# A change to a kernel

A Trainium2 kernel in raw Bass. Each change is traced through the code before it is run; then its result is given, and at the end why.

## The inputs

From the reference program:

~~~python
D_MODEL = 1024
BATCH = 1
SEQ = 256
DEPTH = 2
DEC_BATCH = 8
DEC_SEQ = 1
PAST_LEN = 2048
PAGE_SIZE = 128
D_MIX = D_MODEL
W_A = D_MIX // 2
RG_BLOCKS = 8
RG_BW = W_A // RG_BLOCKS
CONV_W = 4
RG_C = 8.0
W_B = D_MIX - W_A
HG_HEADS = 4
HG_DK = W_B // HG_HEADS
HG_DV = W_B // HG_HEADS
HK = HG_HEADS * HG_DK
HG_CHUNK = 64
D_IN = 2 * W_A + 2 * HK + 2 * W_B
D_FF = ((8 * D_MODEL // 3 + 255) // 256) * 256
N_EXPERTS = 8
TOP_K = 2
N_DENSE = (DEPTH + 1) // 2
N_MOE = DEPTH // 2
EPS = 1e-6
kernel_name = "hymba_style_rglru_hgrn2_moe_adaln_decode"
F32 = jnp.float32
_drawn_inputs = setup_inputs
def setup_inputs(seed: int = 0) -> dict:
    key = jax.random.key(seed)
    ks = iter(jax.random.split(key, 40))
    def nrm(shape, scale=1.0):
        return jax.random.normal(next(ks), shape, F32) * scale
    u = jax.random.uniform(next(ks), (DEPTH, W_A), F32, minval=0.9, maxval=0.999)
    s = u ** (1.0 / RG_C)
    rg_lambda = jnp.log(s) - jnp.log1p(-s)
    return {
        "x_prompt": nrm((BATCH, SEQ, D_MODEL)),
        "x_sample": nrm((DEC_BATCH, DEC_SEQ, D_MODEL)),
        "c_prompt": nrm((BATCH, D_MODEL)),
        "c_sample": nrm((DEC_BATCH, D_MODEL)),
        "state_rglru_h": nrm((DEPTH, DEC_BATCH, W_A)),
        "state_rglru_conv": nrm((DEPTH, DEC_BATCH, CONV_W - 1, W_A)),
        "state_hgrn": nrm((DEPTH, DEC_BATCH, HG_HEADS, HG_DK, HG_DV), 0.5),
        "mod_w": nrm((DEPTH, D_MODEL, 6 * D_MODEL), 0.5 * D_MODEL ** -0.5),
        "mod_b": nrm((DEPTH, 6 * D_MODEL), 0.02),
        "norm1_g": 1.0 + nrm((DEPTH, D_MODEL), 0.02),
        "norm2_g": 1.0 + nrm((DEPTH, D_MODEL), 0.02),
        "w_in": nrm((DEPTH, D_MODEL, D_IN), D_MODEL ** -0.5),
        "conv_w": nrm((DEPTH, CONV_W, W_A), CONV_W ** -0.5),
        "conv_b": nrm((DEPTH, W_A), 0.02),
        "rg_wa": nrm((DEPTH, RG_BLOCKS, RG_BW, RG_BW), RG_BW ** -0.5),
        "rg_ba": nrm((DEPTH, W_A), 0.02),
        "rg_wx": nrm((DEPTH, RG_BLOCKS, RG_BW, RG_BW), RG_BW ** -0.5),
        "rg_bx": nrm((DEPTH, W_A), 0.02),
        "rg_lambda": rg_lambda,
        "rg_out_g": 1.0 + nrm((DEPTH, W_A), 0.02),
        "hg_lb_logits": nrm((DEPTH, HK), 0.1),
        "hg_norm_g": 1.0 + nrm((DEPTH, W_B), 0.02),
        "w_out": nrm((DEPTH, D_MIX, D_MODEL), D_MIX ** -0.5),
        "ffn_w1": nrm((N_DENSE, D_MODEL, D_FF), D_MODEL ** -0.5),
        "ffn_w3": nrm((N_DENSE, D_MODEL, D_FF), D_MODEL ** -0.5),
        "ffn_w2": nrm((N_DENSE, D_FF, D_MODEL), D_FF ** -0.5),
        "router_w": nrm((N_MOE, D_MODEL, N_EXPERTS), D_MODEL ** -0.5),
        "moe_w1": nrm((N_MOE, N_EXPERTS, D_MODEL, D_FF), D_MODEL ** -0.5),
        "moe_w3": nrm((N_MOE, N_EXPERTS, D_MODEL, D_FF), D_MODEL ** -0.5),
        "moe_w2": nrm((N_MOE, N_EXPERTS, D_FF, D_MODEL), D_FF ** -0.5),
        "final_g": 1.0 + nrm((D_MODEL,), 0.02),
    }
def setup_inputs(seed=0):
    import zlib
    import numpy as np
    out = dict(_drawn_inputs(seed))
    spreads = {}
    factors = {'norm1_g': 2.754,
     'norm2_g': 4.389,
     'rg_ba': 8.0,
     'rg_bx': 6.847,
     'rg_out_g': 23.43,
     'hg_norm_g': 8.0,
     'final_g': 7.749}
    for name, (base, spread) in spreads.items():
        noise = np.random.default_rng([zlib.crc32(name.encode()), seed]).standard_normal(out[name].shape)
        drawn = base * np.exp(spread * noise) if base else spread * noise
        out[name] = __import__('jax').numpy.asarray(drawn.astype(out[name].dtype))
    for name, factor in factors.items():
        out[name] = (out[name] * factor).astype(out[name].dtype)
    return out
~~~

## The kernel

This version passes the check below. Parts that the changes do not touch are left out, as marked.

~~~python
import concourse.bass as bass
from concourse import mybir
from contextlib import ExitStack
D = 1024
T = 256
NS = 8
N = T + NS
P = 128
KC = D // P
L = 2
WA = 512
AC = WA // P
H = 4
U = 3072 // P
F = 2816
FC = F // P
NE = 8
CW = 4
EPS = 1e-6
COND = 1 + NS
LOT = 128
MAXLOTS = NE + 2 * N // (LOT + 1)
G = F // 256
R = 9
SLAB = 2048
LEVELS = 8
def trunk(nc, a, o):
# ... lines 28 to 34 left out
    with ctx:
        def sb(name, shape, dt=fp32):
            return ctx.enter_context(nc.sbuf_tensor(name, shape, dt))
        def sem(name):
            return ctx.enter_context(nc.semaphore(name))
# ... lines 40 to 63 stand in the diff
        cond = sb("cond", [P, KC, COND])
        lb = sb("lb", [P, L, H])
        omlb = sb("omlb", [P, L, H])
        coef = sb("coef", [P, L, AC])
        sm = sb("sm", [P, 16, 16])
        iota = sb("iota", [P, P])
        outc = sb("outc", [P, 80])
        outr = [sb(f"outr{l}", [80, P]) for l in range(L)]
        eps = sb("eps", [P, 1])
        ridx = sb("ridx", [P, 3, NE], u32)
# ... lines 74 to 84 stand in the diff
        acc = uT[:, 3 * D:3 * D + KC * N].rearrange("p (c n) -> p c n", n=N)
        rt = uT[:, 5184:5184 + 24 * 3 * NE].rearrange("p (n t e) -> p n t e", t=3, e=NE)
        W4 = H * N
        def lot(i):
            return ar[:, i * W4:(i + 1) * W4].rearrange("p (h n) -> p h n", n=N)
        xc, rg, ig, ag, mu, gt, g2 = (lot(i) for i in range(7))
        LD = [ar[:, 1024 * i:1024 * (i + 1)] for i in range(2)]
        LW = [ar[:, 2048 + 1024 * i:3072 + 1024 * i] for i in range(2)]
# ... lines 93 to 99 stand in the diff
        sel = ar[:, 3072:3456].rearrange("p (t j) -> p t j", j=LOT)
        gat = ar[:, 3456:3840].rearrange("p (t j) -> p t j", j=LOT)
        gatT = ar[:, 3840:3840 + N]
        stmp = ar[:, 4224:4608].rearrange("p (t j) -> p t j", j=LOT)
        fsg = [ar[:, 4608 + N * i:4608 + N * (i + 1)] for i in range(2)]
        sfin = ar[:, 5120:5632]
# ... lines 106 to 108 left out
        class Stream:
            def __init__(self):
                self.pos = self.n = 0
                self.loads = [0] * R
                self.user = [None] * R
            def take(self):
                s = self.pos % R
                before_, self.user[s] = self.user[s], self.n
                self.pos += 1
                self.n += 1
                self.loads[s] += 1
                return s, self.loads[s], before_
            def align(self):
                self.pos += -self.pos % R
        IT = 4 * R
        LS = 3 * G
        full = [sem(f"slot_full{i}") for i in range(R)]
        used = sem("slab_used")
# ... lines 127 to 131 left out
        s_cst = sem("constants_ready")
        s_parT = sem("param_transposed")
        s_par = sem("param_ready")
        s_xTp = sem("x_transposed")
        s_xT = sem("x_ready")
# ... lines 137 to 142 stand in the diff
        s_rs = sem("rsqrt_ready")
        s_h = sem("h_ready")
        s_up = sem("u_psum")
        s_u = sem("u_evacuated")
# ... lines 147 to 175 left out
        s_sfs = sem("final_state_ready")
# ... lines 177 to 201 left out
        s_red = sem("router_exp_in")
        s_re = sem("router_exp")
        s_msk = sem("choice_mask")
        s_rk = sem("ranks_psum")
# ... lines 206 to 212 stand in the diff
        s_mua = sem("moe_act")
        s_yt = sem("moe_y_ready")
        s_yt2 = sem("moe_y_ready_dve")
        s_sc = sem("scatter_psum")
        s_scd = sem("scatter_added")
# ... lines 218 to 222 left out
        s_out = sem("outputs_stored")
# ... lines 224 to 227 left out
        outs = [0]
        class Chain:
            def __init__(self, eng, s, base=0):
                self.eng, self.s, self.n, self.base = eng, s, 0, base
            def __call__(self, ins):
                self.n += 1
                ins.then_inc(self.s, 1)
# ... lines 235 to 240 stand in the diff
            st = Stream()
            def load(src, base_used=None):
                s, _, prev = st.take()
                if prev is not None:
                    sp.wait_ge(used, prev + 1)
                w = src.shape[1] * src.shape[2]
                dst = ring[:, s, 0:w].rearrange("p (k n) -> p k n", k=src.shape[1])
                sp.dma_start(dst, src).then_inc(full[s], 16)
            for l in range(L):
                for g in range(24):
                    load(a["mod_w"][l].rearrange("(k p) n -> p k n", p=P)[:, :, g * 256:(g + 1) * 256])
            for l in range(L):
# ... lines 253 to 256 left out
                if l == 0:
                    for g in range(G):
                        for w in ("ffn_w1", "ffn_w3"):
                            load(a[w][0].rearrange("(k p) n -> p k n", p=P)[:, :, g * 256:(g + 1) * 256])
                    for q in range(4):
                        for k0, k1 in DOWN:
# ... lines 263 to 269 stand in the diff
            w2 = a["moe_w2"][0].rearrange("e (k p) n -> p e k n", p=P)
            def lot_slabs(e, i, first_lot):
                last = [None] * R
                for t in range(LS):
                    last[t % R] = t
                cur = list(last)
                new = [False] * R
# ... lines 277 to 287 stand in the diff
                        dst = ring[:, s, :].rearrange("p (k n) -> p k n", k=2)
                    else:
                        src = (w1, w3)[kind][:, bass.ds(e, 1), :, g * 256:(g + 1) * 256]\
                            .rearrange("p e k n -> p (e k) n")
                        dst = ring[:, s, :].rearrange("p (k n) -> p k n", k=KC)
                    sp.dma_start(dst, src).then_inc(full[s], 16)
            lot_slabs(0, 0, True)
            with sp.Fori(1, NE) as i:
                lot_slabs(i, i, False)
            sp.wait_ge(s_tab, 1)
            lots = sp.value_load(tab[0:1, 0:1], min_val=NE, max_val=MAXLOTS)
            with sp.If(lots > NE):
                with sp.Fori(NE, lots) as i:
                    e = sp.value_load(tab[0:1, bass.ds(i - (NE - 1), 1)], min_val=0, max_val=NE - 1)
                    lot_slabs(e, i, False)
        @block.gpsimd
        def _(pool):
            ch = Chain(pool, c_pool)
            g = nc.gpsimd
            g.memset(gw[:], 0.0).then_inc(s_gwz, 1)
            ch(g.memset(ident[:], 0.0))
            ch(g.affine_select(out=ident[:], in_=ident[:], compare_op=ALU.not_equal, fill=1.0, base=0,
                               pattern=[[-1, P]], channel_multiplier=1))
            ch(g.memset(before[:], 1.0))
            ch(g.affine_select(out=before[:], in_=before[:], compare_op=ALU.is_gt, fill=0.0, base=0,
# ... lines 313 to 322 left out
            g.memset(xaP[:, :, 0:CW - 1], 0.0).then_inc(s_cst, 1)
            for l in range(L):
# ... lines 325 to 327 left out
                for b in range(NS):
                    ins = g.tensor_tensor(out=S[:, b * H:(b + 1) * H, :], in0=S[:, b * H:(b + 1) * H, :],
# ... lines 330 to 332 left out
        def _(pe):
            st = Stream()
            mm = nc.tensor.matmul
            def slab():
                s, n, _ = st.take()
                pe.wait_ge(full[s], 16 * n)
                return ring[:, s, :]
            pe.wait_ge(s_cst, 1)
            pe.wait_ge(s_row, 16 * PARAM_LOADS)
            for t, rows in enumerate((P, 104, P, 96, 96)):
                last = nc.tensor.transpose(ps[t // 4][:, t % 4 * P:t % 4 * P + rows], prow[0:rows, t, :],
                                           ident[0:rows, 0:rows])
            last.then_inc(s_parT, 1)
            pe.wait_ge(s_xrow, 16 * 2)
            for c in range(KC):
# ... lines 348 to 350 left out
                for t in range(2):
                    nc.tensor.transpose(b[:, t * P:(t + 1) * P], xrow[:, t, c * P:(c + 1) * P], ident[:])
                nc.tensor.transpose(b[:, T:N], xrow[0:NS, 2, c * P:(c + 1) * P], ident[0:NS, 0:NS])\
                    .then_inc(s_xTp, 1)
# ... lines 355 to 370 stand in the diff
                    last = mm(ps[0][:, 0:N], mean[D][:], yT[:, k, :], start=(k == 0), stop=(k == KC - 1))
                last.then_inc(s_ms, 1)
            def layer(l):
                mean_square(2 * l + 1, l)
                pe.wait_ge(s_h, 2 * l + 1)
                j = 0
                for grp in ORDER:
                    for half in range(2):
                        w = slab()[:, 0:2048].rearrange("p (k n) -> p k n", k=KC)
                        for m in range(2):
                            if j >= 4:
                                pe.wait_ge(s_u, U * l + j - 3)
                            for k in range(KC):
                                last = mm(ps[j % 4][:, 0:N], w[:, k, m * P:(m + 1) * P], hT[:, k, :],
# ... lines 385 to 388 left out
                        last.then_inc(used, 1)
                    if grp == 4:
                        pe.wait_ge(s_u, U * l + j)
                        for t in range(2):
                            for h in range(H):
                                last = nc.tensor.transpose(ps[4 + t][:, h * P:(h + 1) * P],
                                                           IB[:, h, t * P:(t + 1) * P], ident[:])
# ... lines 396 to 399 left out
                        for c in range(AC):
# ... lines 401 to 448 left out
                for b in range(NS):
                    if b >= 2:
                        pe.wait_ge(s_vbd, NS * l + b - 1)
# ... lines 452 to 456 left out
                pe.wait_ge(s_vbd, NS * (l + 1))
# ... lines 458 to 469 left out
                for g in range(4):
# ... lines 471 to 480 left out
                    last.then_inc(used, 1)
                pe.wait_ge(s_oc, l + 1)
                nc.tensor.transpose(ps[6][0:80, 0:P], outc[:, :], ident[:]).then_inc(s_ocp, 1)
                mean_square(2 * l + 2, l)
                pe.wait_ge(s_h, 2 * l + 2)
            def dense():
                for g in range(G):
                    w1 = slab()[:, 0:2048].rearrange("p (k n) -> p k n", k=KC)
                    w3 = slab()[:, 0:2048].rearrange("p (k n) -> p k n", k=KC)
                    for m in range(2):
# ... lines 491 to 493 left out
                        for x, w in enumerate((w1, w3)):
# ... lines 495 to 499 left out
                            elif m == 1:
                                last.then_inc(used, 1)
                pe.wait_ge(s_fa, FC)
                for q in range(4):
                    if q >= 2:
                        pe.wait_ge(s_fx, 2 * q - 2)
                    for i, (k0, k1) in enumerate(DOWN):
                        w = slab()[:, 0:(k1 - k0) * 256].rearrange("p (k n) -> p k n", k=k1 - k0)
                        for m in range(2):
                            for k in range(k0, k1):
                                last = mm(ps[q % 2 * 2 + m][:, 0:N], w[:, k - k0, m * P:(m + 1) * P],
# ... lines 511 to 513 left out
                        last.then_inc(used, 1)
            def route():
                rows = (P, P, NS)
                pe.wait_ge(s_rtr, 16)
                for t in range(3):
                    for k in range(KC):
                        last = mm(ps[1][0:rows[t], t * NE:(t + 1) * NE], hT[:, k, t * P:t * P + rows[t]],
                                  rtr[:, k, :], start=(k == 0), stop=(k == KC - 1))
                last.then_inc(s_lg, 1)
                for t in range(3):
                    for q in range(2):
# ... lines 525 to 527 left out
                        for c in range(4):
                            last = nc.tensor.transpose(ps[2 + n % 2][0:rows[t], c * P:(c + 1) * P],
                                                       hT[:, 4 * q + c, t * P:t * P + rows[t]], ident[:])
# ... lines 531 to 533 left out
                for t in range(3):
                    o_ = ps[0][0:rows[t], t * NE:(t + 1) * NE]
                    for s in range(t):
                        mm(o_, ones[:, 0:rows[t]], m[:, s, :], start=(s == 0), stop=False)
                    mm(o_, before[0:rows[t], 0:rows[t]], m[0:rows[t], t, :], start=(t == 0), stop=True)
                for t in range(3):
# ... lines 540 to 607 stand in the diff
            route()
            st.align()
            assert st.n == SLABS
            moe()
            pe.wait_ge(s_sq, 2 * L + 1)
            for k in range(KC):
                last = mm(ps[0][:, 0:N], mean[D][:], yT[:, k, :], start=(k == 0), stop=(k == KC - 1))
            last.then_inc(s_ms, 1)
            pe.wait_ge(s_fin, 1)
            rows = (P, P, NS)
            for t in range(3):
                for q in range(2):
# ... lines 620 to 622 left out
                    for c in range(4):
                        last = nc.tensor.transpose(ps[2 + n % 2][0:rows[t], c * P:(c + 1) * P],
                                                   hT[:, 4 * q + c, t * P:t * P + rows[t]], ident[:])
                    last.then_inc(s_ft, 1)
        @block.scalar
        def _(act_):
            A = nc.scalar.activation
            ch = Chain(act_, c_act)
            def rows(name, tile, r0, src, n):
# ... lines 632 to 634 left out
            rows("mod_b", 0, 0, flat(a["mod_b"], "l (c p) -> (l c) p"), 96)
            rows("g1", 0, 96, flat(a["norm1_g"], "l (c p) -> (l c) p"), 16)
# ... lines 637 to 645 left out
            for l in range(L):
                rows("conv", 3 + l, 0, flat(a["state_rglru_conv"][l], "b j (c p) -> (b j c) p"), 96)
            act_.dma_start(xrow[:, 0:2, :], a["x_prompt"][0].rearrange("(t p) c -> p t c", p=P))\
                .then_inc(s_xrow, 16)
            act_.dma_start(xrow[0:NS, 2, :], a["x_sample"].rearrange("b t c -> (b t) c")).then_inc(s_xrow, 16)
            act_.dma_start(S[:, :, :], a["state_hgrn"][0].rearrange("b h d e -> d (b h) e")).then_inc(s_S, 16)
            act_.dma_start(rtr[:, :, :], a["router_w"][0].rearrange("(k p) e -> p k e", p=P)).then_inc(s_rtr, 16)
            for l in range(L):
                act_.dma_start(o["new_conv_sample"][l, :, 0:2, :], a["state_rglru_conv"][l, :, 1:3, :])\
                    .then_inc(s_out, 16)
                outs[0] += 1
            act_.wait_ge(s_gwz, 1)
            def gate_weights(l):
                for x, name in enumerate(("rg_wa", "rg_wx")):
                    for half in range(2):
                        src = a[name][l].rearrange("(c two) i j -> two i c j", two=2)[half]
                        act_.dma_start(gw[64 * half:64 * half + 64, x, :, 64 * half:64 * half + 64], src)\
# ... lines 663 to 665 left out
            ch(A(par[:, 0:232], ps[0][:, 0:232], ACT.Copy))
            ch(A(par[:, 256:480], ps[0][:, 256:480], ACT.Copy))
            A(par[:, 512:608], ps[1][:, 0:96], ACT.Copy).then_inc(s_par, 1)
            act_.wait_ge(s_par, 1)
            A(cond[:, :, 0], par[:, CP:CP + KC], ACT.Tanh, scale=0.5)
            A(cond[:, :, 1:COND], par[:, CS:CS + 64].rearrange("p (b c) -> p c b", c=KC), ACT.Tanh, scale=0.5)\
                .then_inc(s_act0, 1)
            for c in range(KC):
                act_.wait_ge(s_xTp, c + 1)
                A(xT[:, c, :], ps[2 + c % 4][:, 0:N], ACT.Copy).then_inc(s_xT, 1)
# ... lines 676 to 681 stand in the diff
            def norm(n):
                if n == 0:
                    act_.wait_ge(s_xT, KC)
                else:
                    act_.wait_ge(s_x, n)
                A(yT[:, :, :], xT[:, :, :], ACT.Square).then_inc(s_sq, 1)
            def layer(l):
# ... lines 689 to 695 left out
                for grp in ORDER:
                    for m in range(4):
                        if m % 2 == 0:
                            act_.wait_ge(s_up, (U // 2) * l + j // 2 + 1)
                        else:
                            act_.wait_ge(used, 48 + (12 + 4 + 34) * l + j // 2 + 1)
                        dst = xaP[:, m, CW - 1:] if grp == 0 else u[:, 4 * grp + m, :]
                        if grp == 0:
                            ch(A(u[:, m, T:N], ps[j % 4][:, T:N], ACT.Copy))
                            A(dst, ps[j % 4][:, 0:T], ACT.Copy).then_inc(s_u, 1)
                        else:
                            A(dst, ps[j % 4][:, 0:N], ACT.Copy).then_inc(s_u, 1)
# ... lines 708 to 750 left out
                A(keT[:, 1], ps[5][:, :].rearrange("p (h e) -> p h e", h=H), ACT.Copy).then_inc(s_keT, 1)
# ... lines 752 to 757 left out
                A(sfin, ps[6][:, :], ACT.Copy).then_inc(s_sfs, 1)
                act_.wait_ge(s_sfs, l + 1)
                act_.dma_start(o["new_S_prompt"][l, 0].rearrange("h d e -> d h e"),
                               sfin.rearrange("p (h e) -> p h e", h=H)).then_inc(s_out, 16)
# ... lines 762 to 764 left out
                A(yT[:, AC:, :], oT[:, :, :], ACT.Square).then_inc(s_os, 1)
                act_.wait_ge(s_vbd, NS * (l + 1))
                act_.dma_start(o["new_S_sample"][l].rearrange("b h d e -> d (b h) e"), S[:, :, :])\
                    .then_inc(s_out, 16)
# ... lines 769 to 772 left out
                A(ar[:, 0:W4], ar[:, 0:W4], ACT.Exp, scale=-0.5).then_inc(s_ors, 1)
                if l + 1 < L:
                    act_.wait_ge(s_out, 16 * outs[0])
# ... lines 776 to 780 left out
                A(outr[l][:, :], ps[6][0:80, 0:P], ACT.Copy).then_inc(s_or, 1)
                act_.wait_ge(s_or, l + 1)
                for dst, r0, n_ in (
# ... lines 784 to 786 left out
                    act_.dma_start(dst, outr[l][r0:r0 + n_, :]).then_inc(s_out, 16)
                    outs[0] += 1
                for b in range(NS):
                    act_.dma_start(o["new_conv_sample"][l, b, CW - 2].rearrange("(c p) -> c p", p=P),
                                   outr[l][48 + 4 * b:52 + 4 * b, :]).then_inc(s_out, 16)
                    outs[0] += 1
# ... lines 793 to 795 left out
            def LN_OUT(h):
                return ar[:, h * N:(h + 1) * N]
            layer(0)
            for c in range(FC):
                if c % 2 == 0:
                    act_.wait_ge(s_fp, c // 2 + 1)
                else:
                    act_.wait_ge(used, 48 + 16 + c + 1)
                if c >= 2:
                    act_.wait_ge(s_fa, c - 1)
                A(fsg[c % 2], ps[c % 3 * 2][:, 0:N], ACT.Silu).then_inc(s_fs, 1)
            layer(1)
            rws = (P, P, NS)
            for n in range(6):
                act_.wait_ge(s_htp, n + 1)
                A(h2tok[0:rws[n // 2], n // 2, n % 2 * 512:n % 2 * 512 + 512], ps[2 + n % 2][0:rws[n // 2], :],
                  ACT.Copy).then_inc(s_htk, 1)
            act_.wait_ge(s_red, 1)
# ... lines 814 to 828 stand in the diff
            rsqrt(rs[:, :], ps[0][:, 0:N]).then_inc(s_rs, 1)
            for n in range(6):
                act_.wait_ge(s_ft, n + 1)
                A(yrow[0:rws[n // 2], n // 2, n % 2 * 512:n % 2 * 512 + 512], ps[2 + n % 2][0:rws[n // 2], :],
                  ACT.Copy).then_inc(s_fr, 1)
            act_.wait_ge(s_fr, 6)
            act_.dma_start(o["y_prompt"][0].rearrange("(t p) c -> p t c", p=P), yrow[:, 0:2, :])\
                .then_inc(s_out, 16)
            act_.dma_start(o["y_sample"].rearrange("b t c -> (b t) c"), yrow[0:NS, 2, :]).then_inc(s_out, 16)
            outs[0] += 2
            act_.wait_ge(s_out, 16 * outs[0])
        @block.vector
        def _(dve):
            V = nc.vector
            ch = Chain(dve, c_dve)
            tt, ts, stt = V.tensor_tensor, V.tensor_scalar, V.scalar_tensor_tensor
            dve.wait_ge(s_cst, 1)
            ti, si, xi = (ar[:, n * P:(n + 1) * P].bitcast(i32) for n in (0, 1, 2))
            ch(tt(xi, ti, si, ALU.bitwise_xor))
            ch(ts(mask[:, 0, :], xi, 0.0, None, ALU.is_equal))
            for v in range(1, LEVELS):
                sh = ar[:, 3 * P:4 * P].bitcast(i32)
# ... lines 851 to 857 left out
            ch(tt(sm[:, 2, 0:4], l0, sm[:, 6, 0:4], ALU.subtract))
            tt(sm[:, 2, 4:8], l1, sm[:, 6, 0:4], ALU.subtract).then_inc(s_dve0, 1)
# ... lines 860 to 862 left out
            ch(stt(cond[:, :, 0], cond[:, :, 0], 1.0, par[:, CP:CP + KC], ALU.add, ALU.mult))
            ch(stt(cond[:, :, 1:COND], cond[:, :, 1:COND], 1.0,
                   par[:, CS:CS + 64].rearrange("p (b c) -> p c b", c=KC), ALU.add, ALU.mult))
            ts(cond[:, :, :], cond[:, :, :], 0.5, None, ALU.mult).then_inc(s_cond, 1)
# ... lines 867 to 869 left out
            ch(V.reciprocal(q, q))
# ... lines 871 to 881 left out
            ch(tt(sm[:, 10, 0:4], e[:, 0:4], e[:, 4:8], ALU.add))
            ch(V.reciprocal(sm[:, 10, 0:4], sm[:, 10, 0:4]))
            ch(V.memset(lb[:, 0, :], 0.0))
            ch(tt(lb[:, 1, :], e[:, 4:8], sm[:, 10, 0:4], ALU.mult))
# ... lines 886 to 894 stand in the diff
            def modulate(l, which, gcol):
                sc = modT[:, l, (3 * which + 1) * KC:(3 * which + 2) * KC, :]
                shf = modT[:, l, 3 * which * KC:(3 * which + 1) * KC, :]
                ch(stt(modA[:, :, :], sc, 1.0, wide(par[:, gcol + KC * l:gcol + KC * (l + 1)], COND),
# ... lines 899 to 903 left out
                ch(tt(hT[:, :, T:N], hT[:, :, T:N], modA[:, :, 1:COND], ALU.mult))
                tt(hT[:, :, T:N], hT[:, :, T:N], shf[:, :, 1:COND], ALU.add).then_inc(s_h, 1)
            def residual(l, part, c, bank):
                gate = modT[:, l, (3 * part + 2) * KC + c, :]
                stt(xT[:, c, 0:T], bank[:, 0:T], gate[:, 0:1], xT[:, c, 0:T], ALU.mult, ALU.add)
                ch(tt(sm[:, 11, 0:NS], bank[:, T:N], gate[:, 1:COND], ALU.mult))
                return tt(xT[:, c, T:N], xT[:, c, T:N], sm[:, 11, 0:NS], ALU.add)
            def layer(l):
# ... lines 912 to 914 left out
                ch(V.reciprocal(FB, FB))
# ... lines 916 to 981 left out
                V.tensor_copy(oc[:, 4:36].rearrange("p (b c) -> p c b", c=AC), rg[:, :, T:N]).then_inc(s_oc, 1)
# ... lines 983 to 996 left out
                def diff(v):
# ... lines 998 to 1004 left out
                    tt(d4[:, :, 0, :], midb, b4[:, :, 0, :], ALU.subtract).then_inc(s_ld, 1)
# ... lines 1006 to 1038 left out
                for b in range(NS):
                    dve.wait_ge(s_vb, NS * l + b + 1)
                    if b:
                        dve.wait_ge(s_vbd, NS * l + b)
# ... lines 1043 to 1048 left out
                tt(yT[:, AC:, :], yT[:, AC:, :], GB, ALU.mult).then_inc(s_y, 1)
                for c in range(KC):
                    if c % 2 == 0:
                        dve.wait_ge(s_wp, 4 * l + c // 2 + 1)
                    else:
                        dve.wait_ge(used, 48 + 50 * l + 12 + c // 2 + 1)
# ... lines 1055 to 1065 left out
            for c in range(KC):
                if c % 2 == 0:
                    dve.wait_ge(s_fd, c // 2 + 1)
                else:
                    dve.wait_ge(used, 48 + 16 + 22 + 3 * (c // 2 + 1))
# ... lines 1071 to 1092 left out
            tt(rt[:, 19, :, 0], TOP[:, :, 1], TOP[:, :, 0], ALU.subtract).then_inc(s_red, 1)
# ... lines 1094 to 1107 left out
            for i in range(MAXLOTS - NE):
# ... lines 1109 to 1112 left out
                ch(V.reduce_sum(sm[:, 15, i:i + 1], FI, AX.X))
            ch(V.tensor_copy(tab[:, 1:1 + MAXLOTS - NE], sm[:, 15, 0:MAXLOTS - NE]))
            ch(ts(BLK, POS, float(LOT), None, ALU.is_ge))
            ch(stt(T2, OFF, -1.0, io8, ALU.add, ALU.subtract))
            ch(tt(EB, BLK, T2.unsqueeze(1).broadcast_to([P, 3, NE]), ALU.mult))
            ch(tt(EB, EB, io8.unsqueeze(1).broadcast_to([P, 3, NE]), ALU.add))
            ch(stt(GS, EB, float(LOT), POS, ALU.mult, ALU.add))
            for n, oh in enumerate((OH0, OH1)):
                ch(tt(T1, GS, oh, ALU.mult))
                ch(V.reduce_sum(gsl[:, :, n], T1, AX.X))
            V.memset(acc[:, :, :], 0.0).then_inc(s_scd, 1)
            dve.wait_ge(s_scd, 1)
# ... lines 1125 to 1127 left out
            def choose(chain):
                for t in range(3):
                    r = rws[t]
                    g0, g1 = gsl[0:r, t, 0:1], gsl[0:r, t, 1:2]
                    io = iota[0:r, 0:LOT]
                    chain(ts(sel[0:r, t, :], io, g0, None, ALU.is_equal))
                    chain(stt(sel[0:r, t, :], io, g1, sel[0:r, t, :], ALU.is_equal, ALU.add))
                    chain(ts(gat[0:r, t, :], io, g0, wts[0:r, t, 0:1], ALU.is_equal, ALU.mult))
                    chain(ts(stmp[0:r, t, :], io, g1, wts[0:r, t, 1:2], ALU.is_equal, ALU.mult))
# ... lines 1137 to 1166 stand in the diff
            for c in range(KC):
                residual_ins = residual(1, 1, c, acc[:, c, :])
                ch(residual_ins)
            dve.sem_inc(s_x, 1)
            dve.wait_ge(s_rs, 3 * L + 1)
            for c in range(KC):
                ins = stt(hT[:, c, :], xT[:, c, :], par[:, FG + c:FG + c + 1], rs[:, :], ALU.mult, ALU.mult)
            ins.then_inc(s_fin, 1)
ORDER = (3, 2, 0, 4, 1, 5)
ORDER_SLABS = tuple(2 * g + h for g in ORDER for h in range(2))
# ... lines 1177 to 1184 stand in the diff
        "router_w", "moe_w1", "moe_w3", "moe_w2", "final_g"]
_OUTS = [("y_prompt", (1, T, D)), ("y_sample", (NS, 1, D)), ("new_h_prompt", (L, 1, WA)),
         ("new_conv_prompt", (L, 1, CW - 1, WA)), ("new_S_prompt", (L, 1, H, P, P)),
         ("new_h_sample", (L, NS, WA)), ("new_conv_sample", (L, NS, CW - 1, WA)),
         ("new_S_sample", (L, NS, H, P, P))]
def kernel(**inputs):
# ... lines 1191 to 1194 left out
    arrays, ins, outs = {}, {}, {}
    for name in _INS:
        x = np.ascontiguousarray(inputs[name])
        arrays[f"in_{name}"] = x
        ins[name] = nc.dram_tensor(f"in_{name}", x.shape, mybir.dt.from_np(x.dtype), kind="ExternalInput").ap()
    for name, shape in _OUTS:
        outs[name] = nc.dram_tensor(f"out_{name}", shape, mybir.dt.float32, kind="ExternalOutput").ap()
    trunk(nc, ins, outs)
    r = run(nc, [arrays], core_ids=[0])
    return tuple(r.results[0][f"out_{name}"] for name, _ in _OUTS)
~~~

## The check

Each version is built for the chip and then run in the instruction-level simulator with its race detector on. The run must end, and the outputs must be finite and agree with the reference within bounds. A version can fail by a data race, a semaphore race, a deadlock, NaN or inf, wrong values, a read of memory that it has not written, or a refusal by the build. The simulator fills memory that was never written with NaN and refuses most reads of bytes that still belong to an earlier tile.

## Change 1, to the kernel above

~~~diff
--- before.py
+++ after.py
@@ -40,24 +40,27 @@
         ring = sb("ring", [P, R, SLAB])
         xT = sb("xT", [P, KC, N])
         hT = sb("hT", [P, KC, N])
-        yT = sb("yT", [P, KC, N])
         par = sb("par", [P, 5 * P])
         modT = sb("modT", [P, L, 6 * KC, COND])
         uT = sb("uT", [P, U * N])
+        mixed = nc.sbuf_base
+        yT = sb("yT", [P, KC, N])
         AT = sb("AT", [P, 2, H, P])
         ATx = sb("ATx", [P, H, P])
         vtok = sb("vtok", [P, 2, H, P])
         S = sb("S", [P, NS * H, P])
         oT = sb("oT", [P, H, N])
         bT = sb("bT", [P, H, T])
+        xaP = sb("xaP", [P, AC, CW - 1 + T])
+        gw = sb("gw", [P, 2, AC, P])
+        mixed_end = nc.sbuf_base
+        short = nc.sbuf_base
         ar = sb("ar", [P, 7 * H * N])
-        xaP = sb("xaP", [P, AC, CW - 1 + T])
         mask = sb("mask", [P, LEVELS, P], mybir.dt.uint8)
         ident = sb("ident", [P, P])
         ones = sb("ones", [P, P])
         mean = {w: sb(f"mean{w}", [P, P]) for w in (D, WA, P)}
         before = sb("before", [P, P])
-        gw = sb("gw", [P, 2, AC, P])
         rtr = sb("rtr", [P, KC, NE])
         rs = sb("rs", [P, N])
         modA = sb("modA", [P, KC, COND])
@@ -74,11 +77,21 @@
         gsl = sb("gsl", [P, 3, 2])
         wts = sb("wts", [P, 3, 2])
         tab = sb("tab", [P, 8], i32)
+        f32r = mybir.dt.float32r
+        def split_at(name, n, offset, words):
+            return [[nc.alloc_sbuf_tensor_at(f"{name}_{part}{i}", [P, words], f32r,
+                                             offset=offset + 4 * words * (2 * i + x))
+                     for i in range(n)] for x, part in enumerate(("hi", "lo"))]
+        assert 6 * 4 * SLAB <= mixed_end - mixed
+        wH, wL = split_at("slab", 3, mixed, SLAB)
+        (hH,), (hL,) = split_at("tokens", 1, short + 4 * 4608, 1024)
+        aH, aL = split_at("act", 2, short, 256)
         ps = [ctx.enter_context(nc.psum_tensor(f"ps{i}", [P, 512], fp32)) for i in range(8)]
         u = uT[:, :].rearrange("p (c n) -> p c n", n=N)
         XA, GA, QB, FB, IB, GB = (u[:, 4 * i:4 * i + 4, :] for i in range(6))
         prow = uT[:, 0:5 * P].rearrange("p (t c) -> p t c", c=P)
         xrow = uT[:, 1024:1024 + 3 * D].rearrange("p (t c) -> p t c", c=D)
+        modrow = uT[0:COND, 0:24 * P]
         yrow = xrow
         act = uT[:, 0:FC * N].rearrange("p (c n) -> p c n", n=N)
         h2tok = uT[:, 0:3 * D].rearrange("p (t c) -> p t c", c=D)
@@ -93,7 +106,7 @@
         keT = ar[:, 4096:5120].rearrange("p (t h d) -> p t h d", t=2, h=H)
         ke = ar[:, 5120:6144].rearrange("p (h t) -> p h t", h=H)
         vbk = ar[:, 6144:6656].rearrange("p (g e) -> p g e", e=P)
-        hg = ar[:, 0:1024].rearrange("p (c j) -> p c j", j=LOT)
+        hgH, hgL = (x[:, :].rearrange("p (c j) -> p c j", j=LOT) for x in (hH, hL))
         ytok = ar[:, 1024:2048]
         sg = [ar[:, 2048 + 256 * i:2304 + 256 * i].rearrange("p (m j) -> p m j", m=2) for i in range(2)]
         ac = [ar[:, 2560 + 256 * i:2816 + 256 * i].rearrange("p (m j) -> p m j", m=2) for i in range(2)]
@@ -137,6 +150,8 @@
         s_act0 = sem("setup_act")
         s_dve0 = sem("setup_dve")
         s_cond = sem("cond_ready")
+        s_mev = sem("mod_rows")
+        s_mtr = sem("mod_transposed")
         s_mod = sem("mod_ready")
         s_sq = sem("squares_ready")
         s_ms = sem("mean_square_ready")
@@ -206,7 +221,13 @@
         s_tab = sem("lot_table")
         s_sel = sem("lot_choice")
         s_gth = sem("gather_psum")
-        s_hg = sem("gathered")
+        s_hgH = sem("gathered_hi")
+        s_hgL = sem("gathered_lo")
+        s_hi = sem("slab_hi")
+        s_lo = sem("slab_lo")
+        s_aT = sem("moe_act_transposed")
+        s_aH = sem("moe_act_hi")
+        s_aL = sem("moe_act_lo")
         s_gTp = sem("gate_transposed")
         s_gT = sem("gateT_ready")
         s_mus = sem("moe_silu")
@@ -235,6 +256,13 @@
                 self.eng.wait_ge(self.s, self.base + self.n)
         def wide(x, n):
             return x.unsqueeze(len(x.shape)).broadcast_to(list(x.shape) + [n])
+        def slots(eng, i):
+            def at(t):
+                s = t % R
+                per = len(range(s, LS, R))
+                eng.wait_ge(full[s], i * (16 * per) + 16 * (LOADS[s] + t // R + 1))
+                return ring[:, s, :]
+            return at
         block = ctx.enter_context(nc.Block())
         @block.sync
         def _(sp):
@@ -263,7 +291,6 @@
                             load(a["ffn_w2"][0].rearrange("(k p) n -> p k n", p=P)
                                  [:, k0:k1, q * 256:(q + 1) * 256])
             st.align()
-            first = st.n
             held = dict(enumerate(st.user))
             w1 = a["moe_w1"][0].rearrange("e (k p) n -> p e k n", p=P)
             w3 = a["moe_w3"][0].rearrange("e (k p) n -> p e k n", p=P)
@@ -277,11 +304,11 @@
                 for t, (kind, g) in enumerate(LOT_ORDER):
                     s = t % R
                     if new[s]:
-                        sp.wait_ge(used, first + i * LS + cur[s] + 1)
+                        sp.wait_ge(s_lo, i * LS + cur[s] + 1)
                     elif first_lot:
                         sp.wait_ge(used, held[s] + 1)
                     else:
-                        sp.wait_ge(used, first + i * LS - LS + cur[s] + 1)
+                        sp.wait_ge(s_lo, i * LS - LS + cur[s] + 1)
                     cur[s], new[s] = t, True
                     if kind == 2:
                         src = w2[:, bass.ds(e, 1), 2 * g:2 * g + 2, :].rearrange("p e k n -> p (e k) n")
@@ -355,16 +382,22 @@
             pe.wait_ge(s_cond, 1)
             for l in range(L):
                 for half in range(2):
+                    for g in range(12):
+                        n = 24 * l + 12 * half + g
+                        w = slab()[:, 0:2048].rearrange("p (k n) -> p k n", k=KC)
+                        if n >= 2:
+                            pe.wait_ge(s_mev, n - 1)
+                        for k in range(KC):
+                            last = mm(ps[6 + g % 2][0:COND, 0:256], cond[:, k, :], w[:, k, :],
+                                      start=(k == 0), stop=(k == KC - 1))
+                        last.then_inc(used, 1)
+                    pe.wait_ge(s_mev, 24 * l + 12 * half + 12)
                     if l or half:
                         pe.wait_ge(s_mod, 2 * l + half)
-                    for g in range(12):
-                        w = slab()[:, 0:2048].rearrange("p (k n) -> p k n", k=KC)
-                        for m in range(2):
-                            c = 2 * g + m
-                            for k in range(KC):
-                                last = mm(ps[7][:, c * COND:(c + 1) * COND], w[:, k, m * P:(m + 1) * P],
-                                          cond[:, k, :], start=(k == 0), stop=(k == KC - 1))
-                        last.then_inc(used, 1)
+                    for c in range(24):
+                        last = nc.tensor.transpose(ps[1][:, c * COND:(c + 1) * COND],
+                                                   modrow[:, c * P:(c + 1) * P], ident[0:COND, 0:COND])
+                    last.then_inc(s_mtr, 1)
             def mean_square(n, l):
                 pe.wait_ge(s_sq, n)
                 for k in range(KC):
@@ -540,68 +573,71 @@
                     last = mm(ps[0][:, 3 * NE:4 * NE], ones[0:rows[t], :], m[0:rows[t], t, :],
                               start=(t == 0), stop=(t == 2))
                 last.then_inc(s_rk, 1)
+            def gather(n):
+                pe.wait_ge(s_sel, n + 1)
+                for c in range(KC):
+                    for t in range(3):
+                        last = mm(ps[6 + c // 4][:, c % 4 * P:c % 4 * P + P],
+                                  h2tok[0:ROWS[t], t, c * P:(c + 1) * P], sel[0:ROWS[t], t, :],
+                                  start=(t == 0), stop=(t == 2))
+                    if c % 4 == 3:
+                        last.then_inc(s_gth, 1)
+            def turn_gates():
+                for t in range(3):
+                    last = nc.tensor.transpose(ps[2][:, t * P:t * P + ROWS[t]], gat[0:ROWS[t], t, :],
+                                               ident[0:ROWS[t], 0:ROWS[t]])
+                last.then_inc(s_gTp, 1)
             def moe():
-                rows = (P, P, NS)
-                base = list(st.loads)
-                per = [0] * R
-                for t in range(LS):
-                    per[t % R] += 1
                 pe.wait_ge(s_tab, 1)
                 lots = pe.value_load(tab[0:1, 0:1], min_val=NE, max_val=MAXLOTS)
                 pe.wait_ge(s_htk, 6)
+                gather(0)
+                turn_gates()
                 with pe.Fori(0, lots) as i:
-                    seen = [0] * R
-                    pos = [0]
-                    def slab_():
-                        s = pos[0] % R
-                        pos[0] += 1
-                        seen[s] += 1
-                        pe.wait_ge(full[s], i * (16 * per[s]) + 16 * (base[s] + seen[s]))
-                        return ring[:, s, :]
-                    pe.wait_ge(s_sel, i + 1)
                     pe.wait_ge(s_scd, i * KC + 1)
-                    for c in range(KC):
-                        for t in range(3):
-                            last = mm(ps[6 + c // 4][:, c % 4 * P:c % 4 * P + P],
-                                      h2tok[0:rows[t], t, c * P:(c + 1) * P], sel[0:rows[t], t, :],
-                                      start=(t == 0), stop=(t == 2))
-                        if c % 4 == 3:
-                            last.then_inc(s_gth, 1)
-                    pe.wait_ge(s_hg, i * 2 + 2)
-                    for t in range(3):
-                        last = nc.tensor.transpose(ps[6][:, t * P:t * P + rows[t]], gat[0:rows[t], t, :],
-                                                   ident[0:rows[t], 0:rows[t]])
-                    last.then_inc(s_gTp, 1)
-                    def down(g):
-                        w = slab_().rearrange("p (k n) -> p k n", k=2)
-                        pe.wait_ge(s_mua, i * G + g + 1)
-                        for m in range(2):
-                            for n in range(2):
-                                last = mm(ps[4 + n][:, :], ac[g % 2][:, m, :], w[:, m, n * 512:(n + 1) * 512],
-                                          start=(g == 0 and m == 0), stop=(g == G - 1 and m == 1))
+                    pe.wait_ge(s_gT, i + 1)
+                    pe.wait_ge(s_hgL, i * 2 + 2)
+                    def products(out, x, xl, w, wl, start, stop):
+                        mm(out, x, w, start=start, stop=False)
+                        mm(out, x, wl, start=False, stop=False)
+                        return mm(out, xl, w, start=False, stop=stop)
+                    for t, (kind, g) in enumerate(LOT_ORDER):
+                        b = t % 3
+                        pe.wait_ge(s_lo, i * LS + t + 1)
+                        if kind < 2:
+                            if g >= 2:
+                                pe.wait_ge(s_mua, i * G + g - 1)
+                            h_, l_ = (x[b][:, :].rearrange("p (k n) -> p k n", k=KC) for x in (wH, wL))
+                            for k in range(KC):
+                                last = products(ps[2 * kind + g % 2][:, 0:256], hgH[:, k, :], hgL[:, k, :],
+                                                h_[:, k, :], l_[:, k, :], k == 0, k == KC - 1)
+                        else:
+                            pe.wait_ge(s_aL, i * G + g + 1)
+                            h_, l_ = (x[b][:, :].rearrange("p (k n) -> p k n", k=2) for x in (wH, wL))
+                            for m in range(2):
+                                js = slice(m * LOT, (m + 1) * LOT)
+                                for n in range(2):
+                                    cs = slice(n * 512, (n + 1) * 512)
+                                    last = products(ps[4 + n][:, :], aH[g % 2][:, js], aL[g % 2][:, js],
+                                                    h_[:, m, cs], l_[:, m, cs],
+                                                    g == 0 and m == 0, g == G - 1 and m == 1)
                         last.then_inc(used, 1)
-                    for g in range(G):
-                        if g >= 2:
-                            pe.wait_ge(s_mua, i * G + g - 1)
-                        for x in range(2):
-                            w = slab_().rearrange("p (k n) -> p k n", k=KC)
+                        gt_ = AFTER.get(t)
+                        if gt_ is not None:
+                            pe.wait_ge(s_mua, i * G + gt_ + 1)
                             for m in range(2):
-                                for k in range(KC):
-                                    last = mm(ps[2 * x + g % 2][:, m * P:(m + 1) * P],
-                                              w[:, k, m * P:(m + 1) * P], hg[:, k, :],
-                                              start=(k == 0), stop=(k == KC - 1))
-                            last.then_inc(used, 1)
-                        if g:
-                            down(g - 1)
-                    down(G - 1)
+                                last = nc.tensor.transpose(ps[6 + gt_ % 2][:, m * P:(m + 1) * P],
+                                                           ac[gt_ % 2][:, m, :], ident[:])
+                            last.then_inc(s_aT, 1)
+                    gather(i + 1)
                     pe.wait_ge(s_yt, i + 1)
                     pe.wait_ge(s_yt2, i + 1)
-                    pe.wait_ge(s_gT, i + 1)
                     for c in range(KC):
                         if c >= 2:
                             pe.wait_ge(s_scd, i * KC + c)
-                        mm(ps[6 + c % 2][:, 0:N], ytok[:, c * P:(c + 1) * P], gatT, start=True, stop=True)\
+                        mm(ps[c % 2][:, 0:N], ytok[:, c * P:(c + 1) * P], gatT, start=True, stop=True)\
                             .then_inc(s_sc, 1)
+                    turn_gates()
             layer(0)
             dense()
             layer(1)
@@ -676,6 +712,14 @@
             act_.wait_ge(s_dve0, 1)
             A(sm[:, 1, 0:8], sm[:, 0, 0:8], ACT.Exp, scale=-1.0)
             A(sm[:, 3, 0:8], sm[:, 2, 0:8], ACT.Exp).then_inc(s_act0, 1)
+            for l in range(L):
+                for half in range(2):
+                    if l or half:
+                        act_.wait_ge(s_mtr, 2 * l + half)
+                    for g in range(12):
+                        act_.wait_ge(used, 24 * l + 12 * half + g + 1)
+                        A(modrow[:, g * 256:(g + 1) * 256], ps[6 + g % 2][0:COND, 0:256], ACT.Copy)\
+                            .then_inc(s_mev, 1)
             def rsqrt(out, in_):
                 ch(A(out, in_, ACT.Ln, bias=eps[:, 0:1]))
                 return A(out, out, ACT.Exp, scale=-0.5)
@@ -814,15 +858,33 @@
             A(rt[:, 20, :, 0], rt[:, 19, :, 0], ACT.Exp).then_inc(s_re, 1)
             act_.wait_ge(s_tab, 1)
             lots = act_.value_load(tab[0:1, 0:1], min_val=NE, max_val=MAXLOTS)
+            def gathered(n):
+                for q in range(2):
+                    act_.wait_ge(s_gth, n * 2 + q + 1)
+                    A(hgH[:, 4 * q:4 * q + 4, :], ps[6 + q][:, :].rearrange("p (c j) -> p c j", c=4), ACT.Copy)\
+                        .then_inc(s_hgH, 1)
+            act_.wait_ge(s_out, 16 * outs[0])
+            gathered(0)
             with act_.Fori(0, lots) as i:
-                for g in range(G):
-                    act_.wait_ge(used, i * LS + SLABS + LOT_ORDER.index((0, g)) + 1)
-                    if g >= 2:
-                        act_.wait_ge(s_mua, i * G + g - 1)
-                    A(sg[g % 2], ps[g % 2][:, 0:256].rearrange("p (m j) -> p m j", m=2), ACT.Silu)\
-                        .then_inc(s_mus, 1)
+                slot = slots(act_, i)
+                for t in range(LS):
+                    w = slot(t)
+                    act_.wait_ge(used, i * LS + SLABS + t - 2)
+                    A(wH[t % 3][:, :], w, ACT.Copy).then_inc(s_hi, 1)
+                    if t in AFTER:
+                        g = AFTER[t]
+                        act_.wait_ge(used, i * LS + SLABS + LOT_ORDER.index((0, g)) + 1)
+                        if g >= 2:
+                            act_.wait_ge(s_mua, i * G + g - 1)
+                        A(sg[g % 2], ps[g % 2][:, 0:256].rearrange("p (m j) -> p m j", m=2), ACT.Silu)\
+                            .then_inc(s_mus, 1)
+                    if t in DOWN_AT:
+                        g = DOWN_AT[t]
+                        act_.wait_ge(s_aT, i * G + g + 1)
+                        A(aH[g % 2][:, :], ps[6 + g % 2][:, 0:256], ACT.Copy).then_inc(s_aH, 1)
                 act_.wait_ge(used, i * LS + SLABS + LS)
                 A(ytok[:, 0:512], ps[4][:, :], ACT.Copy).then_inc(s_yt, 1)
+                gathered(i + 1)
             act_.wait_ge(s_x, 2 * L)
             A(yT[:, :, :], xT[:, :, :], ACT.Square).then_inc(s_sq, 1)
             act_.wait_ge(s_ms, 3 * L + 1)
@@ -886,9 +948,9 @@
             ch(ts(omlb[:], lb[:], -1.0, 1.0, ALU.mult, ALU.add))
             for l in range(L):
                 for half in range(2):
-                    dve.wait_ge(used, 24 * l + 12 * half + 12)
+                    dve.wait_ge(s_mtr, 2 * l + half + 1)
                     c0 = 24 * half
-                    tt(modT[:, l, c0:c0 + 24, :], ps[7][:, 0:24 * COND].rearrange("p (c b) -> p c b", b=COND),
+                    tt(modT[:, l, c0:c0 + 24, :], ps[1][:, 0:24 * COND].rearrange("p (c b) -> p c b", b=COND),
                        wide(par[:, MODB + 48 * l + c0:MODB + 48 * l + c0 + 24], COND), ALU.add)\
                         .then_inc(s_mod, 1)
             dve.wait_ge(s_mod, 2 * L)
@@ -1137,30 +1199,47 @@
                     chain(tt(gat[0:r, t, :], gat[0:r, t, :], stmp[0:r, t, :], ALU.add))
                 ts(gsl[:, :, :], gsl[:, :, :], float(-LOT), None, ALU.add).then_inc(s_sel, 1)
             choose(ch)
+            def gathered(n):
+                for q in range(2):
+                    dve.wait_ge(s_hgH, n * 2 + q + 1)
+                    tt(hgL[:, 4 * q:4 * q + 4, :], ps[6 + q][:, :].rearrange("p (c j) -> p c j", c=4),
+                       hgH[:, 4 * q:4 * q + 4, :].bitcast(fp32), ALU.subtract).then_inc(s_hgL, 1)
+            def gates(n):
+                dve.wait_ge(s_gTp, n + 1)
+                V.tensor_copy(gatT, ps[2][:, 0:N]).then_inc(s_gT, 1)
+            gathered(0)
+            gates(0)
             CH = 15
             with dve.Fori(0, lots) as i:
                 cm = Chain(dve, c_dvm, i * CH)
                 dve.wait_ge(s_sel, i + 1)
-                for q in range(2):
-                    dve.wait_ge(s_gth, i * 2 + q + 1)
-                    V.tensor_copy(hg[:, 4 * q:4 * q + 4, :], ps[6 + q][:, :].rearrange("p (c j) -> p c j", c=4))\
-                        .then_inc(s_hg, 1)
-                dve.wait_ge(s_gTp, i + 1)
-                V.tensor_copy(gatT, ps[6][:, 0:N]).then_inc(s_gT, 1)
-                for g in range(G):
-                    dve.wait_ge(s_mus, i * G + g + 1)
-                    dve.wait_ge(used, i * LS + SLABS + LOT_ORDER.index((1, g)) + 1)
-                    if g >= 2:
-                        dve.wait_ge(used, i * LS + SLABS + LOT_ORDER.index((2, g - 2)) + 1)
-                    tt(ac[g % 2], sg[g % 2], ps[2 + g % 2][:, 0:256].rearrange("p (m j) -> p m j", m=2),
-                       ALU.mult).then_inc(s_mua, 1)
-                    if g == 3:
+                slot = slots(dve, i)
+                for t in range(LS):
+                    w = slot(t)
+                    dve.wait_ge(s_hi, i * LS + t + 1)
+                    tt(wL[t % 3][:, :], w, wH[t % 3][:, :].bitcast(fp32), ALU.subtract).then_inc(s_lo, 1)
+                    if t in AFTER:
+                        g = AFTER[t]
+                        dve.wait_ge(s_mus, i * G + g + 1)
+                        dve.wait_ge(used, i * LS + SLABS + LOT_ORDER.index((1, g)) + 1)
+                        if g >= 2:
+                            dve.wait_ge(s_aT, i * G + g - 1)
+                        tt(ac[g % 2], sg[g % 2], ps[2 + g % 2][:, 0:256].rearrange("p (m j) -> p m j", m=2),
+                           ALU.mult).then_inc(s_mua, 1)
+                    if t in DOWN_AT:
+                        g = DOWN_AT[t]
+                        dve.wait_ge(s_aH, i * G + g + 1)
+                        tt(aL[g % 2][:, :], ps[6 + g % 2][:, 0:256], aH[g % 2][:, :].bitcast(fp32),
+                           ALU.subtract).then_inc(s_aL, 1)
+                    if t == 9:
                         choose(cm)
                 dve.wait_ge(used, i * LS + SLABS + LS)
                 V.tensor_copy(ytok[:, 512:1024], ps[5][:, :]).then_inc(s_yt2, 1)
+                gathered(i + 1)
                 for c in range(KC):
                     dve.wait_ge(s_sc, i * KC + c + 1)
-                    tt(acc[:, c, :], acc[:, c, :], ps[6 + c % 2][:, 0:N], ALU.add).then_inc(s_scd, 1)
+                    tt(acc[:, c, :], acc[:, c, :], ps[c % 2][:, 0:N], ALU.add).then_inc(s_scd, 1)
+                gates(i + 1)
                 dve.wait_ge(s_scd, i * KC + KC + 1)
                 assert cm.n == CH
             dve.wait_ge(s_scd, lots * KC + 1)
@@ -1177,8 +1256,17 @@
 DOWN = ((0, 8), (8, 16), (16, 22))
 PARAM_LOADS = 4 + 7 + 4 + 2
 LN64 = 6 * 0.6931471805599453
+def _loads():
+    n = [0] * R
+    for pos in range(48 + 16 + 34 + 16):
+        n[pos % R] += 1
+    return n
+LOADS = _loads()
+ROWS = (P, P, NS)
 LOT_ORDER = tuple(x for g in range(G) for x in ([(0, g), (1, g)] + ([(2, g - 1)] if g else []))) + ((2, G - 1),)
 SLABS = 48 + 16 + 34 + 16
+AFTER = {LOT_ORDER.index((1, g)) + 1: g for g in range(G)}
+DOWN_AT = {LOT_ORDER.index((2, g)): g for g in range(G)}
 _INS = ["x_prompt", "x_sample", "c_prompt", "c_sample", "state_rglru_h", "state_rglru_conv", "state_hgrn",
         "mod_w", "mod_b", "norm1_g", "norm2_g", "w_in", "conv_w", "conv_b", "rg_wa", "rg_ba", "rg_wx", "rg_bx",
         "rg_lambda", "rg_out_g", "hg_lb_logits", "hg_norm_g", "w_out", "ffn_w1", "ffn_w3", "ffn_w2",
~~~

### Trace

1. The diff in order.
   - SBUF: `yT`, `xaP` and `gw` move into a span `mixed`..`mixed_end`. `short` marks the start of `ar`.
   - `split_at` places `wH`/`wL` (3 each of 2048 words) over `mixed`, `hH`/`hL` at `short + 18432`, and `aH`/`aL` at `short`. `modrow` is a view of `uT`.
   - `hg` in `ar` becomes `hgH`/`hgL`. Nine semaphores are added or split.
   - `slots` gives Activation and Vector waits on `full`. The SP lot waits move from `used` to `s_lo`.
   - PE modulation uses row products in ps6/ps7 and transposes into ps1. Activation evacuates the row products.
   - The PE lot loop uses three f32r products per term, with the gather and gate transposes moved to the end of the trip.
   - Activation and Vector gain the hi/lo splits. Constants `LOADS`, `AFTER` and `DOWN_AT` are added.

2. Space in `mixed`, in words: yT 8*264=2112, AT 1024, ATx 512, vtok 1024, S 4096, oT 1056, bT 1024, xaP 4*259=1036, gw 1024. The sum is 12908 words, and 6*2048=12288 fit. The persistent allocation is unchanged in size, because the new tensors are overlays. Slab i hi is at 4*2048*(2i) and lo at 2i+1, so they are disjoint.

3. Overlays on `ar` (7392 words). `aH`/`aL` fill words 0..1023, where `hg` stood. `hH` fills 4608..5631 and `hL` 5632..6655. `fsg` (4608..5135) and `sfin` (5120..5631) are earlier users. `ytok` 1024..2047, `sg` 2048..2559, `ac` 2560..3071, `sel` 3072, `gat` 3456, `gatT` 3840..4103 and `stmp` 4224..4607 do not meet them. `sfin` is read by a store DMA; `act_.wait_ge(s_out, 16 * outs[0])` before `gathered(0)` closes that read.

4. Who still reads `mixed` when the splits begin? Wave slab 0 overwrites yT and AT. `A(wH[0])` follows `s_tab`, which Vector raises after routing, after the norm of layer 1. PE's `hT` work needed yT complete. The S store to DRAM is covered by the `s_out` wait, provided `outs[0]` counts it, as it does beside other stores. `gw` is in words 11888..12911, partly under wL[2] (10240..12287), and was last read in layer 1. Later `A(yT..., Square)` overwrites words 0..2111, which are wH[0] and the start of wL[0], after `act_.wait_ge(s_x, 2 * L)`. Vector raises that after the loop's accumulations, so every PE product is behind it.

5. Modulation. For n=0,1 no wait is made; n=2 waits `s_mev >= 1`. Bank 6+g%2: n=12 has g=0 and bank 6, last used by n=10, and waits `s_mev>=11`. Activation waits `used >= n+1`, which is PE's count, and raises `s_mev`. The final `s_mev >= 12` precedes transposes. `modrow` is 24*128=3072 words of uT, rows 0..8. Are `prow` (0..639) and `xrow` (1024..4095) dead? Activation read `prow` transposes' output after `s_parT`; `xTp` evacuations were waited to c+1=8 before its first modrow write. Those are PE's last reads of both. Closed.

6. ps1 carries 24*9=216 columns. Its former content is par transposes, evacuated before `s_par`. The second half waits `s_mod >= 1` before ps1 is rewritten, and Activation waits `s_mtr` before overwriting modrow. ps2..ps5 hold xT and ps6/7 were free. At layer start, ps0..3 are used: ps1 is written at j=1 after `s_h`, which Vector raises after `s_mod >= 2L`. The modulation output [9,256] is cond[:,k,:] transposed times w, and the transpose gives [128,9] at c*9. The identity is [9,9]. Values match. `cond[:, k, :]` is a contiguous 9-column stationary operand.

7. Does Activation's `xT` write matter with `modrow`? No; xT is separate. Activation order also holds: the modulation loop stands before `rsqrt`'s first use, and `gate_weights` precedes. `mean_square(1, 0)` writes ps0 after `s_sq`, raised later by Activation. The par copies of ps0 are finished.

8. Slab counts. G=11, LS=33, R=9. `LOADS` sums positions 0..113: 114 = 12*9+6, so slots 0..5 have 13 and slots 6..8 have 12. The PE calls `st.align()` before `moe`, moving pos to 117 without loads. t=0 takes slot 0. `per` for slot 0 is t=0,9,18,27: four; slots 0..5 have 4, slots 6..8 have 3, total 33. `at(t)` waits i*16*per + 16*(LOADS+t//9+1). Correct, and equal to the removed formula. `R` is a module constant and LOADS is defined after it.

9. SP waits. For the first lot t=0 waits `used` for the held user; t=9 has new[0] and waits `s_lo >= i*33 + 0 + 1`. For i>=1, t=0 waits `s_lo >= i*33-33+27+1`. Vector's `s_lo` increment follows its read of the slab, and its `s_hi` wait follows Activation's read. PE no longer reads the ring. SP is ordered after both readers. The held slot's wait uses `used` of the earlier phases, 114 at most.

10. Activation `wH[t % 3]` waits `used >= i*33 + 114 + t - 2`. PE's `used` after t' slabs of the lot is 114+33i+t'. For t=3 it needs 115: slab 0 done, as required. For i=1, t=0: needs 114+33-2, which means slab 30 done, and 30%3=0 holds since 33 is divisible by 3. For t=0, i=0, it waits 112. Vector's `wL` relies on `s_hi`, which follows the same wait. Vector's direct knowledge of PE's read of wL[t%3] passes through Activation; the chain is transitive.

11. Ordering inside a trip. LOT_ORDER: t0 (0,0), t1 (1,0), t2 (0,1), t3 (1,1), t4 (2,0), t5 (0,2), t6 (1,2), t7 (2,1), ..., t29 (0,10), t30 (1,10), t31 (2,9), t32 (2,10). AFTER: index(1,g)+1, so 2:0, 4:1, 7:2, ..., 31:10. DOWN_AT: 4:0, 7:1, ..., 31:9, 32:10. All AFTER keys are within 0..32.

12. Deadlock test at t=2, g=0. Activation splits wH[2], waits `used` for (0,0), silu. Vector splits wL[2], waits `used` for slab 1, multiplies. PE after slab 2 waits `s_mua >= 1` and transposes into ps6. At t=4: Activation first splits slab 4 (needs used slab 1), then silu g=1 (slab 2), then `s_aT >= i*G+1`, which PE raised after slab 2. Vector: slab 4 lo, mul g=1 needs slab 3, then `s_aH`. PE at t=4 waits `s_lo`, then `s_aL >= 1`, multiplies, then at AFTER[4]=1 waits `s_mua >= 2`. That order closes.

13. At t=5 (0,2), PE waits `s_mua >= 1` for g-2=0; ps0 was read by silu 0, which precedes the multiply. At t=7, Activation's silu g=2 waits `s_mua >= 1`; Vector's multiply waits `s_aT >= 1`, the read of ac[0]. PE's transpose g=2 writes ps6, previously read by aH and aL for g=0; slab 4 consumed `s_aL >= 1` earlier. aH[0] rewrite for g=2 at t=10 needs `s_aT >= 3`, after PE slab 7, after slab 4's read of aH[0]. The last: at t=31, transpose g=10 into ps6, where g=8 was read before slab 28. At t=32 aH waits `s_aT` 11 and PE waits `s_aL` 11. Fine.

14. Matrix directions. Up: stationary hgH[:, k, :] (128 features × 128 tokens), moving 256 weight columns, giving [tokens, 256] in ps[0..3]. ac is [token, m, 128]. The transpose yields [feature, token] at m*P, and down uses aH[:, m*128..] as stationary. Shapes agree. Each output is at most 512 columns. fp32r outputs are written by Activation Copy and Vector subtract with f32r dtype, so rounding occurs on write; inputs are bitcast or fp32. The dropped lo·lo term is small.

15. ps6/ps7 at trip end. PE's `gather(i + 1)` waits `s_sel >= i+2`; Vector's `choose(cm)` at t=9 raises it. Its writes to ps6/ps7 follow `s_aL` 11 (ps6, g=10) and slab 31 for ps7 (g=9). `choose` rewrites sel and gat while PE might still be reading: gather(i) and turn_gates(i) preceded slab 0 of the trip, and Vector at t=9 has seen `used` for later slabs. It also updates gsl, and the trip's first `s_sel` wait is retained.

16. hgH rewrite by `gathered(i+1)` follows `s_gth` from the new gather, hence after all PE reads. ps6 reads: Vector waits `s_hgH` from Activation, so the bank is not read by both at once. PE writes ps7 meanwhile, a different bank. Bank 0/1 at scatter: silu g=10 read ps0 and g=9 ps1 before `s_mua`. c=0 follows. ps2/3 untouched until `turn_gates` writes ps2, whose last reader was multiply g=10 (2+0), done. Next trip's start waits `s_scd >= i*KC+1` and `s_gT >= i+1`; for trip 1 that is all 8 adds plus initial 1, and gates.

17. gatT rewrite by `gates(i+1)` follows all `s_sc` waits, so PE's reads ended. ytok rewrites by Activation at trip i+1 follow `used` of that trip, after PE's scatters. On ps4/ps5 the next trip's first down comes after `s_yt`/`s_yt2` waits. Initial `turn_gates` writes ps2, previously evacuated by h2tok (`s_htk` 6). Initial gather writes ps6/7, ps6 last read for `outr`, earlier.

18. After the loop, PE has run one extra gather, answered by `gathered(lots)` and gates in both engines. `s_sel` reaches lots+1: one initial plus one per trip. Final mean goes to ps0 after `s_sq`, hence after all adds.

19. Is hH's first write ordered against other `ar` users? Routing temporaries in uT are in `rt`; `acc` starts at 3072 and `h2tok` ends there, untouched here. Vector's layer-1 temporaries in `ar` precede `s_sel` 1 on its own queue, and PE's gather behind `s_sel` leads to `s_gth`. For aH at words 0..1023, the layer's `ar[:, 0:W4]` is long consumed. For wH, Activation's write of slab 0 is behind `gathered(0)`, which also waits through Vector's completed chain. Vector's first wL write comes later still.

20. f32r rules. Moving and stationary operands are both f32r tiles, each produced as f32r, so a rounding check is met. In the lot loop the ring slabs stay fp32 and only feed Activation/Vector. `hgH[...].bitcast(fp32)` after rearrange and slice keeps the element size. Transposes use fp32 `ac` with fp32 `ident`. The Vector subtractions read one PSUM operand and one SBUF operand, which is legal.

21. Forecast: the riskiest new access is the overlay of `wH`/`wL` on live mixer tensors, closed by the `s_out` wait and the routing dependency. The hi/lo rotation is closed by `used ... + t - 2`. Remaining doubt lies in overlay handling by the builder and in cumulative semaphore values. No failure follows from the printed lines, so a pass is expected.

Verdict before the run: it passes the check (chance of passing: 77 in 100).

### Result

The version passed the check.

## Why change 1 passed

A near version failed with a data race:

~~~text
RaceCondition: Single-core race (core 0)
WRITE(tokens_hi0_55) without proper synchronization with prior op READ(ar) that updates outputs_stored to 256, but this WRITE only waited on outputs_stored >= 64. The prior op is SDMA packets on HWDGE queue of Activation (qActDynamicHW) engines 0,1,2,3,4,5,6,7,8,9,10,11,12,13,14,15 (#45 on engine 0).
Prior Instruction I-4773 : ACT DMACopy wait:S[final_state_ready]>=2 out=[dt.float32@out_new_S_prompt_set+65536:[[128, 128], [16384, 4], [1, 128]]] in=[dt.float32@ar_set+5120:[[7392, 128], [128, 4], [1, 128]]] queue=qActDynamicHW mode=Copy oob_is_err=True cce_op=AluOpType.bypass single_packet=False ant_dge_precooked=True  update:S[outputs_stored]+=16
[cut]
~~~

From that version to this one:

~~~diff
--- before.py
+++ after.py
@@ -864,4 +864,5 @@
                     A(hgH[:, 4 * q:4 * q + 4, :], ps[6 + q][:, :].rearrange("p (c j) -> p c j", c=4), ACT.Copy)\
                         .then_inc(s_hgH, 1)
+            act_.wait_ge(s_out, 16 * outs[0])
             gathered(0)
             with act_.Fori(0, lots) as i:
~~~

The riskiest overlay is `hH` at `short + 4 * 4608`. It covers words 4608..5631 of `ar`, and `sfin = ar[:, 5120:5632]` lies inside it. Layer 1's `new_S_prompt` store reads `sfin` by DMA, while `gathered(0)` writes `hgH` from the same Activation queue. Issue order does not finish a DMA's reads. Per the Trainium skill's DMA page, the full completion count shows that a transfer has landed. `act_.wait_ge(s_out, 16 * outs[0])` supplies that wait before `gathered(0)`, for every store issued so far.

The near version differs only by lacking that line. Its message names WRITE(tokens_hi0_55) against READ(ar) at offset 5120, in the store that waited `final_state_ready` >= 2, so layer 1. That store brings `outputs_stored` to 256, but the write had waited only for 64. The 64 likely comes from the `if l + 1 < L` wait in layer 0: two convolution copies plus two state stores, 4 × 16.

The same line also orders the `new_S_sample` store's read of `S` before `wH`/`wL` reuse those bytes. The slab rotation holds separately: `used ... + t - 2` frees `wH[t % 3]` and, through `s_hi`, `wL[t % 3]`, after the slab three earlier.

On a chip. No chip run of this version is shown, and a pass in the simulator leaves that open.

The trace in hindsight. The forecast was right. Step 3 decided it: it named `sfin` under `hH`, its store DMA and the `s_out` wait.

Step 20 is false where it says "The Vector subtractions read one PSUM operand and one SBUF operand". The subtraction into `wL` reads the ring slab and `wH`, both in SBUF; only those into `hgL` and `aL` read PSUM. The form is still legal, and both operands start at partition 0. Step 18 is loose where it says "gates in both engines": `gathered(i + 1)` runs on Activation and Vector, but `gates(i + 1)` runs on Vector alone. Its conclusion stands.

Step 4 made the `S` store depend on `outs[0]` counting it, which rests on left-out lines; the 64 in the message fits that count. The pass settles the doubts of step 21 on overlay handling and cumulative semaphore values, for the build and simulator.

To carry over. When a change lays a new tensor over bytes that a store DMA reads, check that the first compute instruction that writes them is ordered behind that store's full completion count, by its own engine's wait or through a chain of waits from an engine that waited, even when the same engine queue issued the store.
